# A change to a kernel

A Trainium2 kernel in raw Bass. Each change is traced through the code before it is run; then its result is given, and at the end why.

## The inputs

From the reference program:

~~~python
D_MODEL = 1024
BATCH = 1
SEQ = 256
DEPTH = 2
N_MIXERS = 2
MLA_HEADS = 8
MLA_Q_RANK = 384
MLA_KV_RANK = 256
MLA_NOPE_DIM = 128
MLA_ROPE_DIM = 64
MLA_V_DIM = 128
ROPE_THETA = 10000.0
MOBA_HEADS = 8
MOBA_HEAD_DIM = D_MODEL // MOBA_HEADS
MOBA_BLOCK = 256
MOBA_TOP_K = 3
REL_BUCKETS = 32
REL_MAX_DISTANCE = 1024
D_FF = 4 * D_MODEL
Q_BLOCK = 128
RMS_EPS = 1e-6
N_MLA_LAYERS = (DEPTH + 1) // 2
N_MOBA_LAYERS = DEPTH // 2
DEPTH_2 = 1
GRID_W = 64
CTX_LEN = 256
EPS = 1e-6
NA_HEADS = 8
HEAD_DIM = 64
NA_WIDTH = NA_HEADS * HEAD_DIM
NA_ROWS = 8
NA_COLS = 16
SSD_HEADS = 8
SSD_HEAD_DIM = 64
SSD_WIDTH = SSD_HEADS * SSD_HEAD_DIM
SSD_GROUPS = 2
SSD_STATE = 128
SSD_CONV = 3
SSD_CHUNK = 128
GN = SSD_GROUPS * SSD_STATE
XBC_WIDTH = SSD_WIDTH + 2 * GN
MIX_WIDTH = NA_WIDTH + SSD_WIDTH
IN_WIDTH = 3 * NA_WIDTH + SSD_WIDTH + XBC_WIDTH + 2 * SSD_HEADS
D_FF_2 = 2816
FFN_CONV = 3
_drawn_inputs = setup_inputs
def setup_inputs(seed=0):
    out = dict(first_inputs(seed))
    for name, value in second_inputs(seed + 1).items():
        if name != "x":
            out[name + "_2"] = value
    return out
def setup_inputs(seed=0):
    import zlib
    import numpy as np
    out = dict(_drawn_inputs(seed))
    spreads = {}
    factors = {'mla_q_a_norm': 5.154,
     'mla_kv_a_norm': 3.461,
     'mla_q_nope_norm': 5.835,
     'mla_q_rope_norm': 8.0,
     'mla_k_nope_norm': 7.248,
     'mla_k_rope_norm': 8.0,
     'moba_q_norm': 8.0,
     'moba_k_norm': 8.0,
     'ctx_2': 5.284,
     'ada_b_2': 4.563,
     'norm1_w_2': 3.671,
     'rpb_2': 8.0,
     'ssd_conv_b_2': 57.518,
     'a_log_2': 3.469,
     'ssd_d_2': 64.0,
     'ssd_norm_w_2': 5.502,
     'norm2_w_2': 3.37,
     'ffn_conv_b_2': 35.345}
    for name, (base, spread) in spreads.items():
        noise = np.random.default_rng([zlib.crc32(name.encode()), seed]).standard_normal(out[name].shape)
        drawn = base * np.exp(spread * noise) if base else spread * noise
        out[name] = __import__('jax').numpy.asarray(drawn.astype(out[name].dtype))
    for name, factor in factors.items():
        out[name] = (out[name] * factor).astype(out[name].dtype)
    return out
~~~

## The kernel

This version passes the check below. Parts that the changes do not touch are left out, as marked.

~~~python
import math
from contextlib import ExitStack
import numpy as np
import concourse.bass as bass
from concourse import mybir
F32 = mybir.dt.float32
F32R = mybir.dt.float32r
I32 = mybir.dt.int32
ALU = mybir.AluOpType
ACT = mybir.ActivationFunctionType
AX = mybir.AxisListType
P = 128
T = 256
D = 1024
KD = D // P
EPS = 1e-6
H = 8
# ... lines 18 to 20 left out
NA = 512
# ... lines 22 to 30 left out
CONSTS = dict(ident=128, inv_freq=32, upto=256, since=256, after=128, before=128, ones=128, causal=384, grid=128)
# ... lines 32 to 34 left out
    at, out = 0, {}
# ... lines 36 to 45 left out
def alternate(steps):
    seq = [(0, 0), (0, 1), (1, 0)]
    for s in range(1, steps):
        seq += [(0, s + 1)] if s + 1 < steps else []
        seq.append((1, s))
# ... lines 51 to 55 left out
def plan():
    small, at = {}, 0
# ... lines 58 to 62 left out
    for name, n, units, group in GEMMS:
        first_chunk[name], first_unit[name] = chunk, unit
        if name in MLPS:
            for is_down, step in alternate(n // 2):
                if not is_down:
                    released.append(("gemm", unit + step + 1))
                elif step < n // 2 - 1:
                    down += 1
                    released.append(("down", down))
                else:
                    released.append(("small", small[MLPS[name]] + 4))
        else:
            per = units * group // max(n, 1)
            for j in range(n):
                if name == "out" and j:
                    released.append(("down", down + 1) if j == 1 else ("gemm", unit + 2 * (j - 1)))
                    down += j == 1
                elif (j + 1) % group:
                    down += 1
                    released.append(("down", down))
                else:
                    released.append(("gemm", unit + per * (j // group + 1)))
# ... lines 85 to 96 left out
    plan_, at = {}, 0
# ... lines 98 to 103 left out
ADA = ada_schedule(0, 10, 8), ada_schedule(10, 24, 8)
GC, GU, RELEASED, SU = plan()
ROOTS = [(0, 2), (2, 4), (4, 8), (24, 40), (8, 24), (40, 48), (48, 56), (0, 2), (0, 2), (8, 24), (24, 40), (0, 2), (0, 2), (0, 2), (0, 2), (0, 2), (0, 1), (1, 2)]
HI0 = dict(m0=0, h1=4, m1=8, hc=12, hx=16, yT=20, m2=22)
LO = dict(m0=4, h1=24, m1=28, hc=48, hx=52, m2=56)
LO0 = dict(mlp0=4, mlp1=28, glu=56)
HID0 = dict(mlp0=0, mlp1=16, glu=32)
RAW = ("h0", "m0", "h1", "m1")
def causal_order():
    seq = [("S", 0), ("S", 1), ("S", 2)]
    for h in range(H):
        seq.append(("P", h))
        if h + 3 < H:
            seq.append(("S", h + 3))
        seq.append(("O", h))
    seq[-3:-1] = [("P", H - 1), ("O", H - 2)]
    return seq, {x: n for n, x in enumerate(seq)}
DECAY = (1, 2, 4, 5, 7, 8, 10, 11)
SEGMENTS = [("G", 0), ("G", 1), ("K", 1), ("F", 0), ("G", 2), ("G", 3), ("F", 1), ("G", 4), ("G", 5), ("F", 2), ("G", 6),
            ("G", 7), ("F", 3)]
SEGMENT_STEP = {("K", 1): 1, **{("G", h): DECAY[h] - 2 for h in range(1, H)}, **{("F", n): 3 * n + 1 for n in range(4)}}
def grid_order():
    first = [("S", 0), ("S", 1), ("G", 0), ("S", 2)]
    steps = []
    for i in range(2 * H):
        steps.append(("P", i))
        steps.extend(x for x in SEGMENTS if SEGMENT_STEP.get(x) == i)
        if i + 3 < 2 * H:
            steps.append(("S", i + 3))
        if i - 1 in DECAY:
# ... lines 134 to 139 stand in the diff
        if kind in ("S", "P", "T"):
            units[(kind, i)] = n
            n += 1
    return first, steps, units
def spread(ap, at, n):
    dims = [list(x) for x in ap.ap]
    dims.insert(1 + at, [0, n])
    return bass.AP(ap.tensor, ap.offset, dims)
def repeated(ap, at, n):
    return bass.AP(ap.tensor, ap.offset + at, [list(ap.ap[0]), [0, n]])
def program(nc, weights, x_in, ctx_in, cols_in, rows_in, consts_in, pos_col_in, t5_pos_in, t5_cols_in, rpb_in, c_dram,
            final_dram, t5_dram, out):
    with ExitStack() as stack:
        def sbuf(name, shape, dt=F32):
            return stack.enter_context(nc.sbuf_tensor(name, shape, dt))
        def sem(name):
            return stack.enter_context(nc.semaphore(name))
        raw = sbuf("raw", [P, 2, SLOT])
        split = sbuf("split", [P, 2, 2, SLOT], F32R)
        acts = sbuf("acts", [P, 2, 2, 2048], F32R)
        x = sbuf("x", [P, 2, D])
        work = sbuf("work", [P, 6144])
        bias = sbuf("bias", [P, 4096])
        gates = sbuf("gates", [P, 2, D])
        arena = sbuf("arena", [P, 14336])
        cols = sbuf("cols", [P, CA[None]])
        rows = sbuf("rows", [P, RA[None]])
        consts = sbuf("consts", [P, KA[None]])
        stat = sbuf("stat", [P, 384])
        half = sbuf("half", [P, 48])
# ... lines 170 to 193 left out
        att = work[:, 0:4096]
        xn = view(work, 4096, 2, D)
        ada_junk = view(arena, 4096, 2, D)
        c_rows = view(arena, 10240, 2, D)
        ident = const("ident")
        q0 = view(arena, 0, 2, H * 192)
        kv = view(arena, 3072, 2, H * 256)
        qnT = view(arena, 7168, H, T)
        knT = view(arena, 9216, H, T)
        qpT = view(arena, 11264, 4, T)
        kpT = view(arena, 12288, T), view(arena, 12800, T)
        kpe2 = view(arena, 12544, 2, 128)
        proj = view(arena, 7168, 2, 704)
        in_w = view(arena, 8576, KD * 384), view(arena, 8576 + KD * 384, KD * 320)
        uq_w = [view(arena, a, 3 * 512) for a in (3072, 4608, 8576)]
        cT = gates[:, :, :].rearrange("p a b -> p (a b)")[:, 0:1280]
        posb, t5d = bias[:, 3072:3520], bias[:, 3776:3808]
        qkv = view(arena, 0, 2, 3 * D)
        q1T = view(arena, 6144, H, T)
        k1T = view(arena, 8192, H, T)
        relu_t = view(arena, 0, 2, 512)
        square_t = view(arena, 1024, 2, 512)
        ctx = view(work, 0, 2, D)
        nqk = view(arena, 0, 2, 2 * NA)
        nv = view(arena, 2048, 2, NA)
        ncv = view(arena, 3072, 2, NA)
        sz = view(arena, 4096, 2, NA)
        nqT = view(arena, 5120, 4, T), view(arena, 8192, 4, T)
        nkT = view(arena, 6144, 4, 2 * T)
        BT = view(arena, 8192, 2, 2 * T)
        CT = view(arena, 9216, 2, T)
        xsr = view(arena, 9728, 2, NA)
        cxsr = view(arena, 10752, 2, NA)
        Bcr = view(arena, 11776, 2, 2, P)
# ... lines 228 to 233 stand in the diff
        xw = view(work, 2048, 2, 2, NA)
        yrow = view(work, 4096, 2, NA)
        h0T = view(work, 5120, 2, NA)
        gact = view(arena, 1024, 2, T)
        prod_t = view(arena, 2048, 2, T)
        final = arena[:, 8192:8192 + D]
        def raw_down(d):
            at = {KF2 - 2: 6144, KF2 - 1: 7168}.get(d, 4096 + D * (d % 2))
            return arena[:, at:at + D]
        def split_down(d):
            return {KF2 - 2: acts[:, 0, :, 0:1024], KF2 - 1: acts[:, 0, :, 1024:2048]}.get(d, acts[:, 1, :, 1024:2048])
        def t5_ind(b):
            return acts[:, b % 2, :, :].rearrange("p a b -> p (a b)")[:, 0:T5N]
        def t5_unit(b, j):
            return SU["t5" + "abcd"[b]] + j
        t5_rows = bias[:, 0:T5N]
        t5w = [acts[:, 0, 1, 1024 + 224 * k:1024 + 224 * (k + 1)] for k in range(2)]
        def grid_half(which, k):
            return which if k >= 4 else 1 - which
        def grid_pair(which, k, a, n):
            return act_pair(grid_half(which, k), k, a, n)
        def act_pair(which, k, a, n):
            return tuple(acts[:, which, p, k * T + a:k * T + a + n] for p in range(2))
        kpe_zeros = sem("rotary_key_zeros")
        x_in_sb, x0_sq = sem("x_loaded"), sem("x_in_squares")
        ident_in_sb, cols_in_sb = sem("identity_loaded"), sem("cols_loaded")
        front_w = [sem(f"front_weights_loaded{i}") for i in range(8)]
        ctx_in_sb = sem("ctx_loaded")
        params_in, consts_in_sb = sem("params_loaded"), sem("consts_loaded")
        zeros_ready = sem("zero_rows_ready")
        rpb_loaded = sem("rpb_loaded")
        w_loaded = [sem(f"w_loaded{i}") for i in range(2)]
        hi_ready, lo_ready = sem("w_hi_ready"), sem("w_lo_ready")
        gemm_ready, down_used = sem("gemm_ready"), sem("chunk_used")
        out_hi, hidden_hi, glu_taps = sem("head_out_hi_ready"), sem("hidden_hi_ready"), sem("glu_outer_taps")
        down_loaded = [sem(f"glu_down_loaded{i}") for i in range(4)]
        down_gated = sem("glu_down_gated")
        down_hi, down_lo, glu_used = sem("glu_down_hi"), sem("glu_down_lo"), sem("glu_down_used")
        act_hi, act_lo = sem("activation_hi_ready"), sem("activation_lo_ready")
        final_in, c_in = sem("final_loaded"), sem("c_rows_loaded")
        t5_pos_sb, t5_inds = sem("t5_params_loaded"), sem("t5_indicators")
        t5_stored = sem("t5_rows_stored")
        t5_bias_in = sem("t5_bias_loaded")
        gemm_free = [sem(f"gemm_free{i}") for i in range(4)]
        small_ready = sem("small_ready")
        small_free = [sem(f"small_free{i}") for i in range(4)]
        dve_step, pool_step = sem("dve_step"), sem("pool_step")
        normed = sem("rows_normed")
        x_normed = [sem(f"x_normed{t}") for t in range(2)]
        x_added, x_sq = sem("gated_product_added"), sem("x_squares_summed")
        latents_normed, heads_normed = sem("latents_normed"), sem("heads_normed")
        sq_ready, sq_used = sem("squares_ready"), sem("squares_used")
        angles, rotations = sem("angles_ready"), sem("rotations_ready")
        max_ready, exp_done, probs_ready = sem("max_ready"), sem("exp_done"), sem("probs_ready")
        silu_c, squared = sem("silu_c"), sem("relu_squared")
        ada_in = [sem(f"ada_in{i}") for i in range(2)]
        ada_used, mod_ready = sem("ada_used"), sem("modulation_ready")
        means_ready, roots_ready = sem("means_ready"), sem("roots_ready")
        conv_mid, conv_act = sem("conv_centre"), sem("conv_activated")
        sp_abs, sp_exp, sp_u, sp_ln = (sem("softplus_" + n) for n in ("abs", "exp", "one_plus", "ln"))
# ... lines 294 to 299 stand in the diff
        glu_mid, glu_act = sem("glu_centre"), sem("glu_activated")
        out_ready, stored = sem("out_ready"), sem("stored")
        def gbank(u):
            return ps[u % 4]
        def sbank(u):
            return ps[4 + u % 4]
        def gemm_out(eng, u, i=None):
            eng.wait_ge(gemm_ready, u + 1 if i is None else 4 * i + (u + 1))
        def gemm_gone(eng, u):
            eng.wait_ge(gemm_free[u % 4], u // 4 + 1)
        def small_out(eng, u):
            eng.wait_ge(small_ready, u + 1)
        def small_gone(eng, u):
            eng.wait_ge(small_free[u % 4], u // 4 + 1)
        class Steps:
            def __init__(self, eng, semaphore):
                self.eng, self.sem, self.n, self.turn = eng, semaphore, 0, 0
            def step(self, ins):
                ins.then_inc(self.sem, 1)
                self.n += 1
            def settle(self):
                self.eng.wait_ge(self.sem, self.n + self.turn)
            def enter(self, i, per, first=0):
                self.turn, self.per, self.before = per * i - per * first if first else per * i, per, self.n
            def leave(self, turns):
                assert self.n == self.before + self.per
                self.turn, self.n = 0, self.before + self.per * turns
        seq_c, unit_c = causal_order()
        first_w, steps_w, unit_w = grid_order()
        def window_unit(kind, i):
            return SU["na"] + unit_w[(kind, i)]
        seg_bank, y_banks, pair_bank = (gbank(GU["out"]), (gbank(GU["out"] + 1), gbank(GU["out"] + 2)),
                                        gbank(GU["out"] + 3))
        def segment_out(eng, kind, i):
            eng.wait_ge(seg_ready, SEGMENTS.index((kind, i)) + 1)
# ... lines 335 to 344 left out
        def quarters_of(n):
            return att[:, 2048 + 512 * n:2560 + 512 * n].rearrange("p (a b) -> p a b", a=4)
# ... lines 347 to 350 left out
        def value_of(name, n, a=0, m=2):
            at = (0 if name == "hx" else 2048) + 512 * n + T * a
            return att[:, at:at + T * m]
# ... lines 354 to 454 left out
        def _(pool):
# ... lines 456 to 473 left out
            for j in range(2):
                ada_load(j, att)
            roots(7, 8)
            for j in range(2, 10):
                pool.wait_ge(ada_used, j - 1)
                ada_load(j, att)
# ... lines 480 to 497 left out
        def _(pe):
# ... lines 499 to 512 left out
            def flip(u, pieces, large=False):
                (gemm_start if large else small_start)(u)
                for at, src in pieces:
                    k, m = src.shape[0], src.shape[1]
                    ins = pe.transpose((gbank if large else sbank)(u)[0:m, at:at + k], src, ident[0:k, 0:k])
# ... lines 518 to 524 left out
            def flip_x(name, units, n, small=False):
                half, t = n // 2, n % 2
                (small_gone if small else gemm_gone)(pe, units + n)
                flip(SU[name] + n, [(P * f, x[:, t, (4 * half + f) * P:(4 * half + f + 1) * P]) for f in range(4)])
            def rows_units(c, u, kts, width, piece, lhs, group=1, i=None, pitch=0, between=None):
                pieces = range(0, width, piece)
                for g in range(group):
                    weights_in(c + g, i, pitch)
                    w = slot(c + g, kts, width)
                    for m, a in enumerate(pieces):
# ... lines 535 to 548 left out
            def project_and_flip(name, attention, to):
# ... lines 550 to 555 left out
                rows_units(c + 2, u + 2, 4, 512, 512, rows_of(1), 2,
                           between=lambda: [flip_x(to, u, n) for n in range(2)])
                for n in (2, 3):
                    flip_x(to, u, n)
            def rows_of(which, kts=0):
                return [lambda k, t=t: act_pair(which, kts + k, t * P, P) for t in range(2)]
            def cols_unit(c, u, feats, which, i=None, pitch=0, of=act_pair):
                w = slot(c, KD, 256)
                gemm_start(u, i)
                for n, (f, wh) in enumerate(zip(feats, which)):
# ... lines 566 to 579 left out
            def mlp(name, norm, steps, tiles, turns, after=None, then=None):
                c0, u0, d0 = GC[name], GU[name], SU[MLPS[name]]
                seq = alternate(steps)
# ... lines 583 to 588 left out
                def down(n, s, i=None):
# ... lines 590 to 592 left out
                    for half_ in range(2):
                        for t in range(2):
                            for k in range(tiles):
                                kt = (s % 2) * 2 + k
                                ins = product(sbank(d0 + 2 * half_ + t)[:, :], act_pair(1, kt, t * P, P),
                                              tuple(p[:, k, 512 * half_:512 * half_ + 512] for p in w),
                                              i is None and s == 0 and k == 0,
                                              i is None and s == steps - 1 and k == tiles - 1)
                            if i is None and s == steps - 1:
# ... lines 602 to 605 left out
                    if i is not None or s < steps - 1:
# ... lines 607 to 633 left out
            def causal_attention(name, scores, value, count, beside):
                for kind, h in seq_c:
# ... lines 636 to 639 left out
                    elif kind == "P":
                        pe.wait_ge(probs_ready, count + h + 1)
                        pr = att[:, 1024 + 512 * (h % 2):1024 + 512 * (h % 2) + 384]
                        flip(u, [(0, pr[:, 256:384]), (P, pr[:, 0:128]), (2 * P, pr[:, 128:256])])
                    else:
                        small_gone(pe, SU[name] + unit_c[("P", h)])
                        small_start(u)
                        pt = att[:, 2048 + 1024 * (h % 2):2048 + 1024 * (h % 2) + 384]
# ... lines 648 to 667 left out
            def latents_flip(u, fs):
                flip(u, [(T * a + P * t, proj[:, t, f * P:(f + 1) * P]) for a, f in enumerate(fs) for t in range(2)])
# ... lines 670 to 732 left out
            def beside0(kind, h):
                if (kind, h) == ("S", 2):
                    ukv_products(1, 2)
                    for u in range(4, 6):
                        gemm_gone(pe, GU["mla_ukv"] + u)
                if (kind, h) == ("O", 0):
                    ukv_products(1, 3)
                if (kind, h) == ("O", 3):
                    for u in range(6, 8):
                        gemm_gone(pe, GU["mla_ukv"] + u)
# ... lines 743 to 760 left out
            def value_products(c, t):
# ... lines 762 to 772 left out
                elif t:
# ... lines 774 to 786 left out
            def beside1(kind, h):
                if (kind, h) == ("S", 2):
                    value_products(2, 1)
                    for u in range(8, 10):
                        gemm_gone(pe, GU["qkv"] + u)
                if (kind, h) in (("O", 0), ("O", 1)):
                    value_products(3, h)
                if (kind, h) == ("O", 3):
                    for u in range(10, 12):
                        gemm_gone(pe, GU["qkv"] + u)
# ... lines 797 to 806 left out
            def gate_rows(g):
                u = GU["gates"] + g
                gemm_start(u)
                for m in range(4):
                    ins = pe.matmul(gbank(u)[:, P * m:P * m + P], repeated(modr[:, :], 16 + 24 * (g // 2) + 4 * (g % 2) + m, P),
                                    ident, start=True, stop=True)
# ... lines 813 to 859 left out
            for j in range(2):
# ... lines 861 to 863 left out
                if j == 0:
                    gemm_gone(pe, GU["dt"])
                    small_start(SU["dtrow"])
                    for n in range(4):
                        ins = pe.transpose(sbank(SU["dtrow"])[:, 16 * n:16 * n + 16], cum[:, P * n:P * n + P],
                                           ident[0:16, 0:16])
# ... lines 870 to 886 left out
            def cumulative_columns():
# ... lines 888 to 890 left out
                for n in range(4):
                    ins = pe.transpose(sbank(u)[:, 16 * n:16 * n + 16], cum[:, P * n:P * n + P], ident[0:16, 0:16])
# ... lines 893 to 896 left out
                for n, (parts) in enumerate((
                        [("after", 0), ("ones", 1)], [("before", 0)], [("after", 1)], [("before", 1), ("ones", 0)])):
                    for m, (tri, t) in enumerate(parts):
                        ins = pe.matmul(b[:, 16 * n:16 * n + 16], const(tri), dA(2 + t), start=m == 0,
                                        stop=m == len(parts) - 1)
# ... lines 902 to 933 left out
            kc, ku = GC["k"], GU["k"]
            rows_units(kc, ku, KD, 256, 256, both[:2])
            flip(SU["brow"], [(P * (2 * t + g), BT[:, g, T + t * P:T + (t + 1) * P]) for t in range(2) for g in range(2)])
            cols_unit(kc, ku + 2, (0, 1), (1, 1), of=grid_pair)
# ... lines 938 to 945 left out
            rows_units(kc + 1, ku + 3, KD, 256, 256, both[:2])
            def segment_start(kind, i):
                n = SEGMENTS.index((kind, i))
                if n:
                    pe.wait_ge(seg_free, n)
                else:
                    gemm_gone(pe, ku + 2)
            def grid_work(kind, i):
                if kind == "S":
                    u = window_unit(kind, i)
                    h, t = i // 2, i % 2
                    if i == 8:
                        pe.wait_ge(seg_free, SEGMENTS.index(("K", 1)) + 1)
# ... lines 959 to 961 left out
                elif kind == "P":
                    pe.wait_ge(probs_ready, 2 * H + i + 1)
                    pr = att[:, 1024 + 512 * (i % 2):1536 + 512 * (i % 2)]
                    flip(window_unit(kind, i), [(P * k, pr[:, P * k:P * k + P]) for k in range(4)])
                elif kind == "O":
                    a = 64 * (i % 2)
                    for t in range(2):
                        small_gone(pe, window_unit("P", 2 * i + t))
                    if i == 0:
                        gemm_gone(pe, ku + 5)
                    elif i % 2 == 0:
                        pe.wait_ge(pair_free, i // 2)
                    pt = view(att, 2048 + 1024 * (i % 2), 4, T)
                    for k in range(4):
                        val = (nv if k < 2 else ncv)[:, k % 2, i * 64:(i + 1) * 64]
                        ins = pe.matmul(pair_bank[a:a + 64, 0:T], val, pt[:, k, :], start=k == 0, stop=k == 3)
                    if i % 2:
                        ins.then_inc(pair_ready, 1)
                elif kind == "G":
                    segment_start(kind, i)
                    for d in range(2):
                        ins = pe.matmul(seg_bank[:, d * T:(d + 1) * T], repeated(ident, 8 * d + i, P),
                                        cum_rows[:, d * T:(d + 1) * T], start=True, stop=True)
                    ins.then_inc(seg_ready, 1)
                elif kind == "K":
                    segment_start(kind, i)
                    pe.wait_ge(nqk_ready, 3)
                    for at, src_ in key_pieces(i):
                        ins = pe.transpose(seg_bank[:, at:at + P], src_, ident)
                    ins.then_inc(seg_ready, 1)
                elif kind == "F":
                    t, d = i // 2, i % 2
                    segment_start(kind, i)
                    for g in range(2):
# ... lines 996 to 1015 stand in the diff
            for u in range(GU["v"], GU["v"] + 4):
                gemm_gone(pe, u)
            for u in range(2):
                small_gone(pe, SU["xsrow"] + u)
            for d in range(2):
                small_gone(pe, SU["state"] + d)
            pe.wait_ge(zeros_ready, 3)
            for kind, i in first_w:
                grid_work(kind, i)
            cols_unit(kc + 1, ku + 5, (0, 1), (1, 1), of=grid_pair)
            for kind, i in steps_w[:-1]:
                grid_work(kind, i)
            def out_chunk(g, half, ks=range(4)):
                weights_in(GC["out"] + 2 * g + half)
                w = slot(GC["out"] + 2 * g + half, 4, 512)
                for t, lhs in enumerate(rows_of(1, 4 * g)):
                    u = GU["out"] + 2 * half + t
                    if g == 0 and 0 in ks:
                        gemm_start(u)
                    for k in ks:
                        ins = product(gbank(u)[:, :], lhs(k), tuple(p[:, k, :] for p in w), g == 0 and k == 0,
                                      g == 1 and k == 3)
                    if g:
                        ins.then_inc(gemm_ready, 1)
                if g == 0 and 3 in ks:
                    ins.then_inc(down_used, 1)
            pe.wait_ge(pair_free, 3)
            pe.wait_ge(y_free, 1)
            pe.wait_ge(seg_free, len(SEGMENTS))
# ... lines 1045 to 1060 left out
            for half_ in range(2):
                for t in range(2):
# ... lines 1063 to 1065 left out
                    pe.matmul(sbank(u)[:, :], ident, x[:, t, 512 * half_:512 * half_ + 512], start=True, stop=False)
# ... lines 1067 to 1098 left out
        def _(act):
# ... lines 1100 to 1105 left out
            def copy(out_, in_, scale=None):
                if scale is None:
                    return act.activation(out_, in_, ACT.Copy)
                return act.activation(out_, in_, ACT.Copy, scale=scale)
            def split_hi(c, i=None, pitch=0):
# ... lines 1111 to 1113 left out
                copy(split[:, c % 2, 0, 0:n], raw[:, c % 2, 0:n]).then_inc(hi_ready, 1)
# ... lines 1115 to 1119 left out
            def empty(u, dst, n=512, scale=None, a=0):
                gemm_out(act, u)
                src = gbank(u)[:, a:a + n]
                copy(dst, src, scale).then_inc(gemm_free[u % 4], 1)
            def small_empty(u, dst, n=512, scale=None):
                small_out(act, u)
                copy(dst, sbank(u)[:, 0:n], scale).then_inc(small_free[u % 4], 1)
# ... lines 1127 to 1130 left out
            def pair_empty(u, dst, scale=None):
                small_out(act, u)
                copy(dst, halves(u), scale).then_inc(small_free[u % 4], 1)
            def cols_hi(name, which=0, ns=range(4)):
                for n in ns:
                    k, t = place(name, n)
                    if which:
                        gemm_gone(act, GU[name] + n)
                    else:
                        small_gone(act, SU[name] + n)
                    copy(tokens_of(which, 0, k, t), quarters_of(n)).then_inc(act_hi, 1)
            def two_hi(name, n):
                which = grid_half(int(name == "hc"), 2 * n) if name in ("hc", "hx") else 0
                large = name in ("hc", "m2")
                (gemm_gone if large else small_gone)(act, (GU if large else SU)[name] + n)
                copy(two_of(which, 0, n), value_of(name, n)).then_inc(act_hi, 1)
# ... lines 1147 to 1149 left out
            def x_squares(units, ns, small=False, gated=None):
                for n in ns:
                    if gated is None:
                        (small_gone if small else gemm_gone)(act, units + n)
# ... lines 1154 to 1158 left out
            def norm_second_tile(root):
                act.wait_ge(roots_ready, root)
                copy(xn[:, 1, :], x[:, 1, :], stat[:, 1:2]).then_inc(x_normed[1], 1)
# ... lines 1162 to 1167 left out
            def project_and_cols(name, to):
# ... lines 1169 to 1172 left out
                cols_hi(to)
                used(GC[name] + 3)
                x_squares(GU[name], range(2, 4))
            def mlp(name, steps, turns, hidden, beside=None, peel=0):
                c0, seq = GC[name], alternate(steps)
# ... lines 1178 to 1196 left out
            def latents_out(u, first, count):
                small_out(act, u)
                for f in range(count):
                    k = first + f
                    ins = copy(cT[:, k * T:(k + 1) * T], sbank(u)[:, f * T:(f + 1) * T], col("c_norm", k, 1))
                ins.then_inc(small_free[u % 4], 1)
            def in_rows(part_, width):
                for t in range(2):
                    u = GU["mla_in"] + 2 * part_ + t
                    gemm_out(act, u)
                    copy(proj[:, t, QR * part_:QR * part_ + width], gbank(u)[:, 0:width], stat[:, t:t + 1])\
                        .then_inc(gemm_free[u % 4], 1)
            def squared_rows(n, u, dst):
# ... lines 1210 to 1212 left out
                act.activation(att[:, 512 * (n % 2):512 * (n % 2) + 512], gbank(u)[:, :], ACT.Square).then_inc(sq_ready, 1)
                copy(dst, gbank(u)[:, :]).then_inc(gemm_free[u % 4], 1)
# ... lines 1215 to 1238 left out
            copy(kpT[0][0:64], sbank(SU["kpe"])[0:64, 0:T])
            copy(kpT[1][64:128], sbank(SU["kpe"])[64:128, 0:T]).then_inc(small_free[SU["kpe"] % 4], 1)
# ... lines 1241 to 1250 left out
            def causal_attention(name, count, beside):
                def probabilities(h):
                    b = h % 2
                    act.wait_ge(max_ready, count + h + 1)
                    for tile, a, n in ((1, 0, 256), (0, 256, 128)):
                        ins = act.activation(att[:, 1024 + 512 * b + a:1024 + 512 * b + a + n],
                                             att[:, 512 * b + a:512 * b + a + n], ACT.Exp,
# ... lines 1258 to 1260 left out
                def transposed(h):
                    u = SU[name] + unit_c[("P", h)]
                    small_empty(u, att[:, 2048 + 1024 * (h % 2):2048 + 1024 * (h % 2) + 384], 384)
                def head_out(h):
                    u = SU[name] + unit_c[("O", h)]
                    small_out(act, u)
                    copy(acts[:, 1, 0, h * T:(h + 1) * T], sbank(u)[:, 0:T]).then_inc(out_hi, 1)
# ... lines 1268 to 1285 left out
            def square_relu(name, beside=None, peel=0):
                def hidden(s, i=None):
# ... lines 1288 to 1293 left out
                    copy(hi, square_t[:, s % 2, :]).then_inc(hidden_hi, 1)
# ... lines 1295 to 1308 left out
            with act.Fori(0, 2) as i:
                for j in range(4):
                    used(c0 + j, i, 4)
                    for m in range(j - 1, j + 1) if j % 2 else ():
# ... lines 1313 to 1315 left out
                        act.activation(att[:, 512 * (m % 2):512 * (m % 2) + 512], gbank(u)[:, :], ACT.Square,
                                       scale=stat[:, m % 2:m % 2 + 1]).then_inc(sq_ready, 1)
                        copy(qkv[:, m % 2, bass.ds(i * 1024 + 512 * (m // 2), 512)], gbank(u)[:, :],
# ... lines 1319 to 1369 left out
            for j in range(4):
# ... lines 1371 to 1378 left out
                for n in (2 * j, 2 * j + 1):
                    u, y, m = conv_units[n]
                    gemm_gone(act, u)
# ... lines 1382 to 1389 left out
            for n, dst in enumerate((xsr[:, 0], xsr[:, 1], cxsr[:, 0], cxsr[:, 1])):
                small_empty(SU["xsrow"] + n, dst)
            used(GC["z"])
            used(GC["z"] + 1)
            for t in range(2):
                u = GU["z"] + t
                gemm_out(act, u)
                act.activation(sz[:, t, :], gbank(u)[:, :], ACT.Silu).then_inc(gemm_free[u % 4], 1)
            small_empty(SU["brow"], Bcr[:, :, :, :].rearrange("p a b c -> p (a b c)"))
            def context_keys(j):
                u = GU["k"] + 3 * j + 2
                gemm_out(act, u)
                copy(nkT[:, 2 * j:2 * j + 2, T:2 * T], gbank(u)[:, :].rearrange("p (a b) -> p a b", a=2))\
                    .then_inc(gemm_free[u % 4], 1)
            context_keys(0)
            used(GC["k"])
            for d in range(2):
                small_empty(SU["state"] + d, h0T[:, d, :])
            for n in range(2):
                u = SU["nq"] + n
                small_out(act, u)
                copy(pair(nqT[0], n)[0:64], halves(u)[0:64], 0.125)
                copy(pair(nqT[1], n)[64:128], halves(u)[64:128], 0.125).then_inc(small_free[u % 4], 1)
            pair_empty(SU["nk"], pair(nkT, 0))
            def pair_out(p):
                act.wait_ge(pair_ready, p + 1)
                copy(acts[:, 1, 0, p * T:(p + 1) * T], pair_bank[:, 0:T]).then_inc(out_hi, 1)
            for i in range(2 * H + 1):
                if i < 2 * H:
                    u = window_unit("S", i)
                    act.wait_ge(max_ready, 2 * H + i + 1)
# ... lines 1421 to 1426 stand in the diff
                    act.activation(E[h % 2], E[h % 2], ACT.Exp).then_inc(seg_exp, 1)
                if i == 1:
                    context_keys(1)
                if i == 14:
                    pair_out(2)
                if i:
                    h, t = (i - 1) // 2, (i - 1) % 2
                    u = window_unit("P", i - 1)
                    small_out(act, u)
                    copy(view(att, 2048 + 1024 * (h % 2), 4, T)[:, :, t * P:(t + 1) * P], halves(u, 4, P))\
                        .then_inc(small_free[u % 4], 1)
                if i == 2:
                    segment_out(act, "K", 1)
                    copy(pair(nkT, 1), seg_bank[:, :].rearrange("p (a b) -> p a b", a=2)).then_inc(seg_free, 1)
                if i in (6, 10):
                    pair_out(i // 4 - 1)
                if i == 12:
                    used(GC["k"] + 1)
            pair_out(3)
            used(GC["out"])
            for n in range(2):
                u = window_unit("T", n)
                small_out(act, u)
                for a in range(2):
                    k = 4 + 2 * n + a
                    ins = copy(acts[:, 1, 0, k * T:(k + 1) * T], sbank(u)[:, T * a:T * (a + 1)],
                               col("ssd_norm", 2 * n + a, 1))
                ins.then_inc(act_hi, 1)
            used(GC["out"] + 1)
            used(GC["out"] + 2)
# ... lines 1457 to 1461 left out
            def down_weights(d, i=None):
# ... lines 1463 to 1466 left out
                copy(split_down(d if i is None else 0)[:, 0, :], raw_down(d if i is None else d % 2)).then_inc(down_hi, 1)
            down_weights(0)
            def glu(s, i=None):
# ... lines 1470 to 1483 left out
                copy(acts[:, 1, 0, T * (s % 4):T * (s % 4) + T], prod_t[:, b, :]).then_inc(hidden_hi, 1)
# ... lines 1485 to 1500 left out
        def _(v):
# ... lines 1502 to 1504 left out
            def means_of(at, widths):
# ... lines 1506 to 1512 left out
                roots.append((at, a))
# ... lines 1514 to 1595 left out
            def add_units(units, ns, small=False, gate=None):
                free, bank = (small_free, sbank) if small else (gemm_free, gbank)
                for n in ns:
# ... lines 1599 to 1603 left out
                    else:
                        tm = att[:, 512 * n:512 * (n + 1)]
                        v.tensor_tensor(tm, bank(u)[:, :], gates[:, gate, 512 * half:512 * (half + 1)], ALU.mult)\
                            .then_inc(free[u % 4], 1)
                for n in ns:
                    (small_gone if small else gemm_gone)(v, units + n)
                if gate is not None:
                    for n in ns:
                        half, t = n // 2, n % 2
                        dst = x[:, t, 512 * half:512 * (half + 1)]
                        v.tensor_tensor(dst, dst, att[:, 512 * n:512 * (n + 1)], ALU.add).then_inc(x_added, 1)
# ... lines 1615 to 1621 left out
            def project_and_cols(name, to, gain):
# ... lines 1623 to 1626 left out
                for n in range(2):
                    cols_scale(to, n, gain)
                used(c + 2)
                for n in range(2):
                    cols_lo(to, n)
                add_units(u, range(2, 4))
                for n in range(2, 4):
                    cols_scale(to, n, gain)
                for n in range(2, 4):
                    cols_lo(to, n)
                used(c + 3)
            def mlp(name, steps, hidden, beside):
                c0, seq = GC[name], alternate(steps)
# ... lines 1640 to 1709 left out
            for u in range(2):
                gemm_gone(v, GU["mla_in"] + u)
# ... lines 1712 to 1715 left out
            for u in range(2, 4):
                gemm_gone(v, GU["mla_in"] + u)
# ... lines 1718 to 1726 left out
            kt = [view(att, 2048 + 64 * k, 2, 32) for k in range(4)]
            for k, (a, r) in enumerate(((0, 0), (1, 1), (1, 0), (0, 1))):
# ... lines 1729 to 1739 left out
            tm = [view(att, 2048 + 512 * k, 2, 8, 32) for k in range(4)]
            def scale_q_rope():
                v.wait_ge(roots_ready, 4)
                for u in range(2):
                    gemm_gone(v, GU["mla_uq"] + u)
# ... lines 1745 to 1749 left out
            def scale_q_nope(t):
                if t == 0:
                    v.wait_ge(roots_ready, 5)
                    for u in range(2, 6):
                        gemm_gone(v, GU["mla_uq"] + u)
# ... lines 1755 to 1759 left out
            def rotate_q(t):
                settle()
                for k, (a, r) in enumerate(((0, 0), (1, 1), (1, 0), (0, 1))):
# ... lines 1763 to 1771 left out
            def scale_k_nope(c):
                v.wait_ge(roots_ready, 6 + c)
                for u in range(2 * c, 2 * c + 2):
                    gemm_gone(v, GU["mla_ukv"] + u)
# ... lines 1776 to 1778 left out
            def head_squares(n):
# ... lines 1780 to 1782 left out
                sq = att[:, 512 * t:512 * t + 512].rearrange("p (a b) -> p a b", a=heads_)
                v.tensor_reduce(stat[:, at:at + heads_], sq, AX.X, ALU.add).then_inc(sq_used, 1)
# ... lines 1785 to 1811 left out
            def causal_attention(name, scale, bias_of, count, beside=None):
                def logits(h):
# ... lines 1814 to 1816 left out
                    lg = att[:, 512 * b:512 * b + 384]
# ... lines 1818 to 1820 left out
                    step(v.tensor_reduce(stat[:, 57 + 2 * b:58 + 2 * b], lg[:, 0:256], AX.X, ALU.max, negate=True))
                    v.tensor_reduce(stat[:, 56 + 2 * b:57 + 2 * b], lg[:, 256:384], AX.X, ALU.max, negate=True)\
                        .then_inc(max_ready, 1)
                def normalise(h):
# ... lines 1825 to 1828 left out
                    pr = att[:, 1024 + 512 * b:1024 + 512 * b + 384]
# ... lines 1830 to 1861 left out
            def ada_rows(layer, n):
                if n == 5 and layer == 0:
                    v.wait_ge(silu_c, 1)
                for j, t, which in ADA[layer].get(n, ()):
# ... lines 1866 to 1871 left out
                    ins = v.tensor_tensor_reduce(out=ada_junk[:, t, :], accum_out=modr[:, f:f + 1], scale=1.0, scalar=0.0,
                                                 in0=(bias if layer else att)[:, 2048 * (j % 2) + D * t:2048 * (j % 2) + D * (t + 1)],
# ... lines 1874 to 1913 left out
            def heads_scaled(n):
                v.wait_ge(roots_ready, 10 + n)
                for u in range(4 * n, 4 * n + 4):
                    gemm_gone(v, GU["qkv"] + u)
# ... lines 1918 to 1925 left out
            for i in range(2):
                for j in range(4):
                    used(GC["qkv"] + 4 * i + j)
                    for m in range(j - 1, j + 1) if j % 2 else ():
                        v.wait_ge(sq_ready, 4 * i + 11 + m)
                        sq = att[:, 512 * (m % 2):512 * (m % 2) + 512].rearrange("p (a b) -> p a b", a=4)
                        at = 8 + 16 * i + 8 * (m % 2) + 4 * (m // 2)
                        v.tensor_reduce(stat[:, at:at + 4], sq, AX.X, ALU.add).then_inc(sq_used, 1)
# ... lines 1934 to 1981 left out
            for g in range(4):
                gemm_gone(v, GU["gates"] + g)
# ... lines 1984 to 2039 left out
            def rotate(n):
# ... lines 2041 to 2043 left out
                tm = [view(att, 1024 * (n % 2) + 256 * k, heads_, 32) for k in range(4)]
                for k, (a, r) in enumerate(((0, 0), (1, 1), (1, 0), (0, 1))):
# ... lines 2046 to 2052 left out
                gemm_gone(v, u)
# ... lines 2054 to 2089 left out
            for t in range(2):
                small_gone(v, SU["xsrow"] + t)
                step(v.tensor_tensor(heads(yrow[:, t, :]), heads(xsr[:, t, :]), spread(row("ssd_d"), 1, 64), ALU.mult))
# ... lines 2093 to 2108 left out
            def window_logits(i):
# ... lines 2110 to 2114 left out
                v.tensor_reduce(stat[:, 56 + b:57 + b], sbank(u)[:, :], AX.X, ALU.max, negate=True)\
                    .then_inc(max_ready, 1)
            def window_normalise(i):
# ... lines 2118 to 2121 left out
                pr = att[:, 1024 + 512 * b:1536 + 512 * b]
                v.tensor_scalar(pr, pr, stat[:, 64 + b:65 + b], None, ALU.mult).then_inc(probs_ready, 1)
            def pair_lo(p):
                v.wait_ge(out_hi, 2 * H + p + 1)
                v.tensor_tensor(acts[:, 1, 1, p * T:(p + 1) * T], pair_bank[:, 0:T],
                                acts[:, 1, 0, p * T:(p + 1) * T].bitcast(F32), ALU.subtract)\
                    .then_inc(pair_free, 1)
            parts = ((0, 256, 0, 0), (256, 384, 128, 1), (384, 512, 256, 0), (512, 768, 256, 1))
            def decay(h):
# ... lines 2131 to 2137 left out
                for n, (a, e, src, t) in enumerate(parts):
# ... lines 2139 to 2146 left out
            def matrix(h):
                v.wait_ge(seg_exp, h + 1)
                if h >= 2:
                    v.wait_ge(y_used, h - 1)
                for n, (a, e, src, t) in enumerate(parts):
                    c = 96 + 16 * t + h if n < 2 else 96 + 16 * t + 8 + h
                    ins = v.scalar_tensor_tensor(Wm[:, h % 2, a:e], E[h % 2][:, a:e], stat[:, c:c + 1],
# ... lines 2154 to 2158 left out
            def carried_rows(n):
                t, d = n // 2, n % 2
                tm = arena[:, 1024:1536]
# ... lines 2162 to 2166 left out
                v.wait_ge(seg_free, SEGMENTS.index(("F", n)) + 1)
                settle()
                step(v.tensor_tensor(yrow[:, t, :], yrow[:, t, :], tm, ALU.add))
            def gated_rows(t):
                v.wait_ge(y_ready, t + 1)
                settle()
                v.tensor_tensor(yrow[:, t, :], y_banks[t][:, :], yrow[:, t, :], ALU.add).then_inc(y_free, 1)
                v.wait_ge(y_free, t + 1)
                step(v.tensor_tensor(yrow[:, t, :], yrow[:, t, :], sz[:, t, :], ALU.mult))
            def rows_means():
                settle()
                for t in range(2):
                    sum_squares(yrow[:, t, :], att[:, 512 * t:512 * (t + 1)], t)
                settle()
                means_of(0, [(2, NA)])
            def rows_scaled():
                v.wait_ge(roots_ready, len(roots))
                for t in range(2):
                    ins = v.tensor_scalar(yrow[:, t, :], yrow[:, t, :], stat[:, t:t + 1], None, ALU.mult)
                    if t:
                        ins.then_inc(normed, 1)
                    else:
                        step(ins)
            v.wait_ge(rpb_loaded, 16)
            for i in range(2 * H + 1):
                if i < 2 * H:
                    window_logits(i)
                if i:
                    window_normalise(i - 1)
                if i % 3 == 0 and 3 <= i <= 12:
                    carried_rows(i // 3 - 1)
                if i in DECAY:
                    decay(DECAY.index(i))
                if i - 1 in DECAY:
# ... lines 2201 to 2210 stand in the diff
            pair_lo(3)
            rows_scaled()
            used(GC["out"])
            for n in range(2):
                u, at = window_unit("T", n), (4 + 2 * n) * T
                v.wait_ge(act_hi, HI0["yT"] + n + 1)
                for a in range(2):
                    ins = v.scalar_tensor_tensor(acts[:, 1, 1, at + a * T:at + (a + 1) * T], sbank(u)[:, a * T:(a + 1) * T],
                                                 col("ssd_norm", 2 * n + a, 1),
                                                 acts[:, 1, 0, at + a * T:at + (a + 1) * T].bitcast(F32),
                                                 ALU.mult, ALU.subtract)
                    if a == 0:
                        step(ins)
                ins.then_inc(small_free[u % 4], 1)
            used(GC["out"] + 1)
            for n in range(2):
                add_units(GU["out"], (n,), gate=0)
            used(GC["out"] + 2)
            for n in range(2, 4):
                add_units(GU["out"], (n,), gate=0)
            def down_low(d, i=None):
                k, w = 0 if i is None else i, split_down(d if i is None else 0)
                v.wait_ge(down_hi, 4 * k + (d + 1))
                v.tensor_tensor(w[:, 1, :], raw_down(d if i is None else d % 2), w[:, 0, :].bitcast(F32), ALU.subtract)\
                    .then_inc(down_lo, 1)
            def gate_down(s, i=None):
                k, w = 0 if i is None else i, raw_down(s if i is None else s % 2)
                if i is None and s >= KF2 - 2:
                    v.wait_ge(down_loaded[2 + s % 2], 16)
                else:
# ... lines 2241 to 2316 left out
def constants():
# ... lines 2318 to 2324 left out
    put("ident", np.eye(P))
# ... lines 2326 to 2338 left out
def kernel(**inputs):
# ... lines 2340 to 2350 left out
    def mlp(layer):
        parts = (chunks(g["mlp_w_in"][layer], KD, 256), chunks(g["mlp_w_out"][layer], 2, D))
        return np.stack([parts[down][step] for down, step in alternate(FF // 256)])
# ... lines 2354 to 2410 left out
    t5_cols[:, :, 64] = np.append(t5_thresholds()[1:], 1.0)
# ... lines 2412 to 2435 left out
        return nc.dram_tensor(name, a.shape, mybir.dt.from_np(a.dtype), kind="ExternalInput").ap()
# ... lines 2437 to 2446 left out
~~~

## The check

Each version is built for the chip and then run in the instruction-level simulator with its race detector on. The run must end, and the outputs must be finite and agree with the reference within bounds. A version can fail by a data race, a semaphore race, a deadlock, NaN or inf, wrong values, a read of memory that it has not written, or a refusal by the build. The simulator fills memory that was never written with NaN and refuses most reads of bytes that still belong to an earlier tile.

## Change 1, to the kernel above

~~~diff
--- before.py
+++ after.py
@@ -134,6 +134,8 @@
             steps.append(("Y", DECAY.index(i - 1)))
         if i % 2 == 0 and i:
             steps.append(("O", i // 2 - 1))
+        if i - 2 in DECAY[1::2]:
+            steps.append(("X", DECAY.index(i - 2) // 2))
     steps.append(("O", H - 1))
     units, n = {}, 0
     for kind, i in first + steps + [("T", 0), ("T", 1)]:
@@ -228,6 +230,7 @@
         cbm = view(arena, 12288, 2, 768)
         cum, cum_rows = arena[0:16, 13824:14336], arena[:, 13824:14336]
         tmp = lambda k: arena[:, 12288 + 64 * k:12352 + 64 * k]
+        yt = lambda p: att[:, T * (p % 2):T * (p % 2) + T]
         E = (work[:, 0:768], arena[:, 0:768])
         Wm = view(arena, 10752, 2, 768)
         xsT = view(work, 4096, 4, 2 * T)
@@ -294,6 +297,7 @@
         a_exp, dA_ready, ecum_ready = sem("a_exp"), sem("dA_ready"), sem("exp_cum")
         xw_ready, seg_exp = sem("xw_ready"), sem("seg_exp")
         seg_ready, seg_free = sem("segment_ready"), sem("segment_free")
+        yt_out = sem("turned_state_pair_copied")
         y_ready, y_free = sem("state_rows_ready"), sem("state_rows_free")
         pair_ready, pair_free = sem("head_pair_ready"), sem("head_pair_free")
         w_mat, y_used, nqk_ready = sem("mask_matrix_ready"), sem("mask_matrix_used"), sem("nqk_rotated")
@@ -996,20 +1000,26 @@
                         ins = pe.matmul(seg_bank[:, g * 256:(g + 1) * 256], CT[:, g, t * P:(t + 1) * P],
                                         h0T[:, d, g * 256:(g + 1) * 256], start=True, stop=True)
                     ins.then_inc(seg_ready, 1)
-                else:
+                elif kind == "X":
                     if i == 0:
                         for u in (ku + 3, ku + 4):
                             gemm_gone(pe, u)
+                    pe.wait_ge(yt_out, i + 1)
+                    for t in range(2):
+                        ins = pe.transpose(y_banks[t][:, i * P:(i + 1) * P], yt(i)[:, t * P:(t + 1) * P], ident)
+                        if i == H // 2 - 1:
+                            ins.then_inc(y_ready, 1)
+                else:
+                    a, wm = 64 * (i % 2), Wm[:, i % 2, :]
+                    if i == 0:
+                        gemm_gone(pe, ku + 5)
+                    elif i % 2 == 0:
+                        pe.wait_ge(yt_out, i // 2)
                     pe.wait_ge(w_mat, i + 1)
-                    wm = Wm[:, i % 2, :]
-                    for t, parts in enumerate(([(0, 0), (384, 0), (512, 1)], [(128, 0), (256, 1), (640, 1)])):
-                        for m, (at, tile) in enumerate(parts):
-                            ins = pe.matmul(y_banks[t][:, i * 64:(i + 1) * 64], wm[:, at:at + P],
-                                            xsr[:, tile, i * 64:(i + 1) * 64], start=m == 0, stop=m == 2)
-                        if i == H - 1:
-                            ins.then_inc(y_ready, 1)
-                    if i < H - 1:
-                        ins.then_inc(y_used, 1)
+                    for m, (tile, at, to, n) in enumerate(((0, 0, 0, T), (0, 384, 0, P), (1, 256, P, P), (1, 512, 0, T))):
+                        ins = pe.matmul(pair_bank[a:a + 64, T + to:T + to + n], xsr[:, tile, i * 64:(i + 1) * 64],
+                                        wm[:, at:at + n], start=m == 0, stop=m == 3)
+                    ins.then_inc(y_used, 1)
             for u in range(SU["nq"], SU["nq"] + 2):
                 small_gone(pe, u)
             small_gone(pe, SU["nk"])
@@ -1421,6 +1431,10 @@
                     act.activation(att[:, 1024 + 512 * (i % 2):1536 + 512 * (i % 2)], sbank(u)[:, :], ACT.Exp,
                                    bias=stat[:, 56 + i % 2:57 + i % 2], accum_out=stat[:, 60 + i % 2:61 + i % 2])\
                         .then_inc(small_free[u % 4], 1)
+                if i - 3 in DECAY[1::2]:
+                    p = DECAY.index(i - 3) // 2
+                    act.wait_ge(y_used, 2 * p + 2)
+                    copy(yt(p), pair_bank[:, T:2 * T]).then_inc(yt_out, 1)
                 if i - 1 in DECAY:
                     h = DECAY.index(i - 1)
                     act.wait_ge(seg_free, SEGMENTS.index(("G", h)) + 1)
@@ -2201,10 +2215,8 @@
                     matrix(DECAY.index(i - 1))
                 if i == 13:
                     used(GC["k"] + 1)
-                if i == 14:
-                    gated_rows(0)
-                if i == 16:
-                    gated_rows(1)
+                if i in (15, 16):
+                    gated_rows(i - 15)
                 if i in (6, 10, 15):
                     pair_lo(i // 4 - 1)
             rows_means()
~~~

### Trace

1. The diff, hunk by hunk.
 - `grid_order`: adds `("X", p)` at the steps where `i - 2 in DECAY[1::2]`, that is i = 4, 7, 10, 13 for p = 0..3.
 - Views: `yt(p) = att[:, T*(p%2) : +T]`, so columns 0:256 or 256:512 of `work`.
 - Semaphore `yt_out`.
 - PE: "X" transposes `yt(i)` into `y_banks`; "Y" writes the transposed product into `pair_bank[a:a+64, T:2T]`. `y_ready` moves to X, and `y_used` is now raised for all 8 heads.
 - ACT: at i = 5, 8, 11, 14 it waits for `y_used` and copies `pair_bank[:, T:2T]` to `yt(p)`.
 - VectorE: `gated_rows` moves from i = 14, 16 to i = 15, 16.

2. PE order, worked from `grid_order`: step 2: P2 G2 S5 Y0 O0; step 3: P3 G3 S6 Y1; step 4: P4 F1 S7 O1 X0; step 5: P5 G4 S8 Y2; step 6: P6 G5 S9 Y3 O2; step 7: P7 F2 S10 X1; step 10: P10 F3 S13 O4 X2; step 12: P12 S15 Y7 O5; step 13: P13 X3; step 14: P14 O6. X is not in `("S", "P", "T")`, so the unit numbering is unchanged.

3. Does the new product have the right arithmetic? `parts` places forward tile 0 at 0:256, forward tile 1 at 256:384 (tokens 128:256), backward tile 0 at 384:512 (tokens 0:128) and backward tile 1 at 512:768. The new tuples (0,0,0,T), (0,384,0,P), (1,256,P,P), (1,512,0,T) read exactly those. The m = 0 matmul covers all 256 columns with `start=True`, and later ones accumulate. X transposes 128 feature rows of heads 2p and 2p+1 into columns P*p, where the old code put heads at 64*i. The arithmetic closes.

4. Can the start flags of O and Y, which now share `pair_bank`, damage each other? The Trainium skill's PSUM page says that a starting matmul clears bits, not data, over the whole bank on the quadrants written. Each O group (4 matmuls) and each Y group (4 matmuls) closes before the next one starts on PE, and matmuls complete in program order, so no open group loses its bits. Closed.

5. Deadlock? X0 at step 4 needs ACT i = 5. That ACT turn needs S5 (step 2), P3 (step 3) and `y_used` 2 from Y0 and Y1 (steps 2 and 3), and VectorE's turn 4 needs G2 (step 2). X1 at step 7 needs S8 (step 5), Y3 (step 6), and `pair_out(0)` after O1 (step 4). X2 at step 10 needs S11 (step 8), Y5 (step 9), and `pair_out(1)` after O3 (step 8). X3 at step 13 needs S14 (step 11), P12 and Y7 (step 12). O6 needs `pair_free` 3 from VectorE turn 15, whose `gated_rows(0)` needs X3, already issued. No cycle appears in the printed waits.

6. First use of `pair_bank`: Y0 now runs before O0 and has `gemm_gone(pe, ku + 5)`. `context_keys(1)` on ACT at i = 1 supplies that increment. Closed.

7. Who else owns the bytes of `yt`? `att = work[:, 0:4096]`, and `E = (work[:, 0:768], arena[:, 0:768])`. So `yt(0)` is columns 0:256 of `E[0]`, and `yt(1)` is columns 256:512 of it. `E[0]` serves the even heads 0, 2, 4, 6. Their decays are at VectorE turns 1, 4, 7, 10, and their exponentials on ACT are at i = 2, 5, 8, 11. The copies come at i = 5, 8, 11, 14. Three of the four fall in the same ACT turn as an exponential on `E[0]`.

8. ACT turn i = 5 by hand. The S5 exponential comes first. Then i − 3 = 2, p = 0: `act.wait_ge(y_used, 2)` and `copy(yt(p), pair_bank[:, T:2 * T]).then_inc(yt_out, 1)` writes work 0:256. Next, i − 1 = 4, h = 2: a wait on `seg_free` for G2, then `act.activation(E[h % 2], E[h % 2], ACT.Exp).then_inc(seg_exp, 1)`, which reads and writes work 0:768 in place.

9. Could head 2's decay be written after the copy, so that the copy is harmless? The S5 exponential waited for `max_ready` 2H+6, raised by `window_logits(5)` at VectorE turn 5, after `decay(2)` at turn 4. The body of `decay` is left out, but the exponential has only E as input, so its logits must be there before it. If written by turn 4, they are overwritten in 0:256 by `yt(0)` and head 2's mask matrix is wrong. If any write came later, it would meet the copy with no wait on `yt_out`, which VectorE does not have in the changed code. Neither reading saves the bytes.

10. What orders X0's read against the exponential? For X0, PE's only new wait is `pe.wait_ge(yt_out, i + 1)`, then it transposes `yt(0)[:, 0:128]` and `[:, 128:256]`. After the copy ACT waits only for `seg_free`, a matter between VectorE and G2, issued on PE two steps before X0. No semaphore raised by X0 is awaited: `y_ready` is raised only at i == 3, and none by p = 0. So ACT's in-place write of work 0:256 and PE's read of it are unordered. The same happens at i = 8 with `yt(1)` and head 4, and at i = 11 with `yt(2)` and head 6. This is a data race by printed lines.

11. Is the shared bank a second one? O1 on PE follows Y1 and writes `pair_bank[64:128, 0:T]`. Its P2 and P3 copies are done by ACT i = 4. The copy at ACT i = 5 reads `pair_bank[:, T:2T]` after `y_used` 2, raised by Y1 just ahead of O1. Nothing printed holds O1 off the copy or the copy off O1. The Trainium skill's PSUM page says that two engines on one bank and quadrant at once collide even on disjoint columns. Likewise Y2 waits for `yt_out` 1 and `w_mat` 3, not for `pair_free`, so it can write while `pair_out(0)` reads at ACT i = 6. The disjoint columns do not close this.

12. `gated_rows`: X3 raises `y_ready` once per t, giving 1 and 2, which `v.wait_ge(y_ready, t + 1)` matches; turns 15 and 16 come after `carried_rows(3)` at turn 12. Legality: ACT reads PSUM and writes SBUF, and the transposes take fp32 SBUF input into PSUM; both are allowed. Closed.

13. Weighing. The overlap of `yt` with `E[0]` is met first, around ACT turn 5: PE's read of `yt(0)` against ACT's in-place exponential has no order on any schedule. The PSUM bank overlap of O1 with the copy is a further race in the same stretch. The wrong head 2 values would show only in the outputs at the end, so the race report is expected first.

Verdict before the run: it fails with a data race (chance of passing: 3 in 100).

### Result

The version produced NaN or inf.

~~~text
NonfiniteError: dt.float32@work_set:[[6144, 128], [1, 768]]_acted has 9125 nonfinite elements, 9.282430013020832%
~~~

## Trying a fix

Steps 7 to 9 found it: the `[1, 768]` tensor at `work` 0:768 is `E[0]`; the exponential met `yt` rows there, leaving 9125 of 98304 nonfinite. `yt` needs columns outside `E[0]` and the probabilities: 768:1024. Step 11's bank overlap needs waits.

~~~diff
--- before.py
+++ after.py
@@ -231,5 +231,5 @@
         cum, cum_rows = arena[0:16, 13824:14336], arena[:, 13824:14336]
         tmp = lambda k: arena[:, 12288 + 64 * k:12352 + 64 * k]
-        yt = lambda p: att[:, T * (p % 2):T * (p % 2) + T]
+        yt = lambda p: att[:, 3 * T:4 * T]
         E = (work[:, 0:768], arena[:, 0:768])
         Wm = view(arena, 10752, 2, 768)
@@ -976,4 +976,6 @@
                     elif i % 2 == 0:
                         pe.wait_ge(pair_free, i // 2)
+                    if i:
+                        pe.wait_ge(yt_out, min(H // 2, i - i // 3))
                     pt = view(att, 2048 + 1024 * (i % 2), 4, T)
                     for k in range(4):
@@ -1016,4 +1018,6 @@
                     elif i % 2 == 0:
                         pe.wait_ge(yt_out, i // 2)
+                    if i > 1:
+                        pe.wait_ge(pair_free, (i + 1) // 3)
                     pe.wait_ge(w_mat, i + 1)
                     for m, (tile, at, to, n) in enumerate(((0, 0, 0, T), (0, 384, 0, P), (1, 256, P, P), (1, 512, 0, T))):
~~~

Columns 768:1024 miss `E[0]` and the probabilities. One buffer suffices: copy p waits for Y(2p+1), issued after X(p-1). O1, O2, O4 and O5 now follow copies 0 to 3; Y2 and Y5 follow the two pair readers. O5's wait needs ACT turn 14, where the copy stands before `pair_out(2)`, so no cycle appears. The remaining risk is a left-out user of those columns or a left-out wait; passing is likely. Chance of passing: 85 in 100.

The patched version passed the check.

The run confirms that `att[:, 3 * T:4 * T]` is free for `yt`, which rested on left-out lines, and that the added waits build no deadlock; the version was not run on a chip. It cures the overwrite. The waits for the shared bank were not tested alone and are not proven. Given up are the second `yt` buffer and the overlap of O1, O2, O4 and O5 with the copies and of Y2 and Y5 with the pair readers; for O3, O6 and O7 the `yt_out` wait adds nothing.

## Why change 1 failed

A later instruction's live operand must not be overwritten before it reads it. The rule comes from the code: the exponential takes its only input from the buffer that it also writes. Before the change no instruction put head products there. They accumulated in `y_banks` and stayed in PSUM until `gated_rows`. A chip would be harmed too, since ACT issues the copy ahead of the exponential.

The trace in hindsight. Step 13 went wrong: "The wrong head 2 values would show only in the outputs at the end". Steps 7 to 9 had found the overwrite, but nobody asked what an exponential makes of it. The printed `ACT.Exp` on `E[h % 2]` carries no bias or scale, so large products can overflow it at once, on ACT's own order, whatever PE does.

Step 10's missing order between X0's transpose and the exponential stands by the printed waits, but the run stopped on the nonfinite result and reported no race. The patched version removes the conflict, as `yt` no longer overlaps `E`.

Step 11's second fault stands by the PSUM page as a chip hazard, and no run reported it. It is also wider than the step says: O2, O4 and O5 can meet a copy as O1 does, Y5 can meet the readers of pair 1 as Y2 can meet those of pair 0, and `pair_lo` on VectorE reads the bank as well as `pair_out`. The patched version keeps the shared bank and puts `yt_out` and `pair_free` waits between these accesses.

To carry over. When a change puts a scratch view over a buffer with an alias such as `E`, list that buffer's live span turn by turn; if an exponential reads the overwritten bytes, large values can give inf at that instruction, before wrong outputs or a race report are seen.
